# A change to a kernel

A Trainium2 kernel in raw Bass. Each change is traced through the code before it is run; then its result is given, and at the end why.

## The inputs

From the reference program:

~~~python
D_MODEL = 2048
BATCH = 1
SEQ = 256
DEPTH = 2
GRID_W = 64
CTX_LEN = 256
ROPE_THETA = 10000.0
Q_BLOCK = 128
LN_EPS = 1e-6
RMS_EPS = 1e-6
A_HEADS = 8
A_Q_LORA = 768
A_KV_LORA = 512
A_NOPE = 128
A_ROPE = 64
A_V = 128
A_SCALE = (A_NOPE + A_ROPE) ** -0.5
B_HEADS = 8
B_KV_HEADS = 2
B_GROUP = B_HEADS // B_KV_HEADS
B_HEAD_DIM = 128
B_SCALE = B_HEAD_DIM ** -0.5
A_WIDTH = A_HEADS * A_V
B_WIDTH = B_HEADS * B_HEAD_DIM
ATTN_WIDTH = A_WIDTH + B_WIDTH
ATTN_IN = A_Q_LORA + A_KV_LORA + A_ROPE + B_WIDTH + 2 * B_KV_HEADS * B_HEAD_DIM + ATTN_WIDTH
C_EXPAND = 2
C_WIDTH = C_EXPAND * D_MODEL
C_GROUPS = 16
C_GROUP_DIM = C_WIDTH // C_GROUPS
N_EVEN = (DEPTH + 1) // 2
N_ODD = DEPTH // 2
DEEPNORM_ALPHA = (2.0 * DEPTH) ** 0.25
DEEPNORM_BETA = (8.0 * DEPTH) ** -0.25
DEPTH_2 = 1
MIX_WIDTH = D_MODEL
HEAD_DIM = 128
DELTA_WIDTH = MIX_WIDTH // 2
N_DELTA_HEADS = DELTA_WIDTH // HEAD_DIM
DILATED_WIDTH = MIX_WIDTH - DELTA_WIDTH
N_BRANCH = 3
ATTN_BLOCK = 128
def setup_inputs(seed=0):
    out = dict(first_inputs(seed))
    for name, value in second_inputs(seed + 1).items():
        if name != "x":
            out[name + "_2"] = value
    return out
def setup_inputs(seed=0):
    import zlib
    import numpy as np
    out = dict(_drawn_inputs(seed))
    spreads = {}
    factors = {'ctx': 8.0,
     'c_ctx': 4.612,
     'ada_b': 8.0,
     'w_in_attn': 2.682,
     'wq_b': 8.0,
     'q_lora_norm': 8.0,
     'kv_lora_norm': 8.0,
     'wkv_b': 3.773,
     'q_norm_b': 8.0,
     'k_norm_b': 8.0,
     'norm_mix_w_2': 3.936,
     'delta_norm_w_2': 6.729,
     'norm_ffn_w_2': 11.956,
     'norm_final_w_2': 7.927}
    for name, (base, spread) in spreads.items():
        noise = np.random.default_rng([zlib.crc32(name.encode()), seed]).standard_normal(out[name].shape)
        drawn = base * np.exp(spread * noise) if base else spread * noise
        out[name] = __import__('jax').numpy.asarray(drawn.astype(out[name].dtype))
    for name, factor in factors.items():
        out[name] = (out[name] * factor).astype(out[name].dtype)
    return out
~~~

## The kernel

This version passes the check below. Parts that the changes do not touch are left out, as marked.

~~~python
from contextlib import ExitStack
import itertools
import math
import numpy as np
import concourse.bass as bass
from concourse import mybir
F32 = mybir.dt.float32
F32R = mybir.dt.float32r
I32 = mybir.dt.int32
ALU = mybir.AluOpType
ACT = mybir.ActivationFunctionType
AX = mybir.AxisListType
D = 2048
KT = 16
# ... lines 15 to 20 left out
SLAB = 53132
# ... lines 22 to 41 left out
    cols, at, n = {}, [], 0
# ... lines 43 to 49 left out
    return cols, np.ascontiguousarray(np.concatenate(at, axis=1))
def constants():
# ... lines 52 to 65 left out
    first = [("cosA", np.tile(ca, (2, 1))), ("sinA", sign * np.tile(sa, (2, 1))), ("cosB", cb), ("sinB", sign * sb)]
# ... lines 67 to 74 left out
    up = (p[:, None] <= p[None, :]).astype(np.float32)
# ... lines 76 to 87 left out
    return {"base": blocks(base), "first": blocks(first), "fft": blocks(fft), "dil": blocks(dil), "delta": blocks(delta)}
# ... lines 89 to 94 left out
class Linear:
    def __init__(self, name, w, kts, segs, outs, split, rows=0, roll=0, apart=None):
# ... lines 97 to 103 left out
        for i, (m, cols) in enumerate(outs):
# ... lines 105 to 109 left out
        self.us = []
MIXER = [("qkv", 2), ("qkv", 3), ("z", 0), ("z", 1), ("qkv", 0), ("qkv", 1), ("qkv", 4), ("qkv", 5)]
# ... lines 112 to 120 left out
def plan():
# ... lines 122 to 125 left out
    for b in range(8):
        add(("ada", b), ("ada_w", 0), KT, [(512 * b, 512)], [(128, 512)], split=False)
    w = ("w_in_attn", 0)
    add("cq", w, KT, [(0, 768)], full * 6)
    add("qb0", w, KT, [(1344, 512)], full * 4)
    add("ckv", w, KT, [(768, 512)], full * 8)
# ... lines 132 to 142 left out
    for half in range(2):
        for b in range(4):
            add(("fg", half, b), w, KT, [(4096 + 2048 * half + 512 * b, 512)], full * 4, apart="columns")
# ... lines 146 to 152 left out
            add(("d" + x, hf), w, KT, [(base + 1024 * br + 256 * hf, 256) for br in range(3)], full * 6)
    add("ab", w, KT, [(4096, 32)], [(32, T)])
    for name, b in MIXER:
        add((name, b), w, KT, [((3072 if name == "z" else 0) + 512 * b, 512)], full * 4)
    for b in range(4):
        add(("oM", b), ("w_out_2", 0), KT, [(512 * b, 512)], full * 4, roll=8)
    for half in range(2):
        for b in range(11 * half, 11 * half + 11):
            add(("ff", b), ("w_ffn_in_2", 0), KT, [(256 * b, 256), (5632 + 256 * b, 256)], full * 4)
# ... lines 162 to 173 stand in the diff
        if L.name == PAIR[0]:
            order += [(name, n) for n in range(L.n) for name in PAIR]
        elif L.name in (ATT_FIRST[0][0], OUT_FIRST[0][0]):
            order += ATT_FIRST if L.name == ATT_FIRST[0][0] else OUT_FIRST
        elif L.name not in begun and L.name not in (PAIR[1], ATT_FIRST[2][0], OUT_FIRST[2][0]):
            order += [(L.name, n) for n in range(L.n)]
    units = []
    for name, n in order:
        L = lin[name]
        L.us.append(len(units))
        assert len(L.us) == n + 1
        units.append((L, L.cuts[n], L.cuts[n + 1]))
    assert all(len(L.us) == L.n for L in ls)
    return lin, units, head
LIN, UNITS, HEAD = plan()
# ... lines 189 to 192 left out
def pack_units(inputs):
    out = np.empty(OFFSETS[-1], np.float32)
    for u, (L, k0, k1) in enumerate(UNITS):
# ... lines 196 to 201 left out
        if L.apart == "columns":
# ... lines 203 to 205 left out
def pack_later(inputs):
    w = np.asarray(inputs["ada_w"])
    out = np.empty((len(LATER), 8, 128, 1024), np.float32)
    for n, (layer, blk) in enumerate(LATER):
# ... lines 210 to 215 left out
def plan_later():
    steps, ends = {}, {}
    first, n = LIN["ckv"].us[0], 0
    last, fg = LIN[("oA", 2)].us[3], LIN[("fg", 0, 2)].us[0]
    credit = 0.0
    for u in range(first, len(UNITS)):
        if n == 128 or last < u < fg or (n == 96 and u < fg):
            continue
        credit += 96 / (last + 1 - first) if u < fg else 1.0
# ... lines 225 to 233 left out
    assert n == 128 and min(u for u, ns in steps.items() if 96 in ns) >= fg
    return steps, ends
LATER_STEPS, LATER_ENDS = plan_later()
RAW_OF = [u % 6 if u < len(HEAD) - 4 else (u + 2) % SLOTS for u in range(len(UNITS))]
SPLIT = list(itertools.accumulate((L.split for L, _, _ in UNITS), initial=0))
HIGH_OF = [(SPLIT[u] % (4 if u < len(HEAD) - 4 else HIGH)) if UNITS[u][0].split else None for u in range(len(UNITS))]
def before(of):
    last, out = {}, []
    for u, b in enumerate(of):
        out.append(last.get(b) if b is not None else None)
# ... lines 244 to 259 stand in the diff
    def restart(self):
        self.held = {}
    def up(self, sem, *names, by=1):
        self.held[sem] = self.held.get(sem, 0) + by
        for n in names:
            self.value[n] = (sem, self.held[sem])
        return self.handle(sem), by
    def now(self, sem):
        return self.handle(sem), self.held.get(sem, 0)
class Banks:
# ... lines 270 to 274 left out
    def claim(self, ring, name):
        i = self.turn.get(ring, 0)
        self.turn[ring] = i + 1
        b = ring[i % len(ring)]
        before = self.holds.get(b)
        self.holds[b] = name
        self.where[name] = b
        return b, before
# ... lines 283 to 288 stand in the diff
TAIL = (0, 1, 2, 3)
class Blank:
    def then_inc(self, sem, n):
        return self
    def wait_ge(self, sem, n):
        return self
    def dma_start(self, *a, **k):
        return self
# ... lines 297 to 330 left out
def under(first, rates, second):
    for n in rates:
        run_on(first, n)
        run_on(second)
        yield
def program(nc, a, out, cmaps):
    with ExitStack() as ctx:
        made = {}
        def sem(name):
            if name not in made:
                made[name] = ctx.enter_context(nc.semaphore(name))
            return made[name]
        base = -(-nc.sbuf_base // 32) * 32
        ctx.enter_context(nc.sbuf_tensor("slab", [128, SLAB], F32))
# ... lines 345 to 350 left out
        psum = [ctx.enter_context(nc.psum_tensor(f"bank{i}", [128, 512], F32)) for i in range(8)]
        tally, banks = Tally(sem), Banks()
        counting = [True]
        up, now = tally.up, tally.now
        def at(*name):
            if counting[0]:
                return None, 0
            s, v = tally.value[name]
            return sem(s), v
        def ps(*name):
            return psum[banks.where[name]]
        def claim(e, ring, *name):
            b, before = banks.claim(ring, name)
            if before is not None:
                e.wait_ge(*at("out", *before))
            return psum[b]
# ... lines 367 to 374 left out
        class Region:
# ... lines 376 to 385 left out
            def const(self, name):
                cols, width = cmaps[name]
                v = self.take(width)
                named = {k: v[:, c:c + n] for k, (c, n) in cols.items()}
# ... lines 390 to 410 left out
        end, K.at = K.at, acc_at
# ... lines 412 to 429 left out
        xt, ct = R.take(2, D), R.take(2, D)
        R.at = (R.size - UNIT) // 8 * 8
        raw.append((piece(R.base + R.at, UNIT, F32), piece(R.base + R.at, UNIT, F32R)))
        own = R.take(2, 2, 512)
        R.at = mark
        gate, gate_r = R.place(KT, T)
        (cq, cqr), (ckv, ckvr), kpe = R.place(6, T), R.place(4, 512), R.take(512)
# ... lines 437 to 442 left out
        qb, kb, vb = R.take(8, T), R.take(2, 512), R.take(4, T)
# ... lines 444 to 461 left out
        R.at = norm_at
        n1 = norm_place()
        R.at = 0
# ... lines 465 to 479 left out
        R.at = after_H
# ... lines 481 to 487 left out
        mark1, R.at = R.at, mix_at
        Pt, rt = [R.take(4, T)], [R.take(512)]
        assert R.at <= mix_at + 8 * T
        R.at = mark1
# ... lines 492 to 497 left out
        R.at = mark0
# ... lines 499 to 527 left out
        R.at = after_H
# ... lines 529 to 551 left out
        def first_unit(name):
            return LIN[name].us[0]
        att = [(h, qt) for h in list(range(8, 16)) + list(range(8)) for qt in range(2)]
        NATT = len(att)
        def sync_program(e):
            for u, (L, k0, k1) in enumerate(UNITS):
# ... lines 558 to 560 left out
                e.dma_start(unit_view(raw[RAW_OF[u]][0], u), src).then_inc(*up(f"w_slot{RAW_OF[u]}", ("landed", u), by=16))
            for b in (3, 0, 1, 2):
                e.wait_ge(*at("stored row", b))
                e.dma_start(out[0, 0:128, b * 512:(b + 1) * 512], osb[b]).then_inc(*up("out_dma", ("out stored", 0), by=16))
# ... lines 565 to 567 left out
        def pe_unit(e, name, n, held, operands, ready=None):
            L = LIN[name]
            u, k0, k1 = L.us[n], L.cuts[n], L.cuts[n + 1]
            e.wait_ge(*at("lo", u) if L.split else at("landed", u))
            sets = [(q, x) for q, members in enumerate(L.groups) for x in range(len(members))]
            steps = [(kt, q, x) for kt in range(k0, k1) for q, x in sets]
            by_output = n == L.n - 1 and name in ENDS
            if by_output:
                for kt in range(k0, k1):
                    for step in (ready(kt) if ready is not None else []):
                        e.wait_ge(*at(*step))
                steps = [(kt, q, x) for q, x in sets for kt in range(k0, k1)]
            for kt, q, x in steps:
                i, m, off, cols = L.groups[q][x]
                if not by_output and q + x == 0:
                    for step in (ready(kt) if ready is not None else []):
                        e.wait_ge(*at(*step))
                if kt == 0 and x == 0:
                    held[q] = claim(e, LINS, "lin", name, q)
                o = held[q][0:m, off:off + cols]
                first, last = kt == 0 and x == 0, kt == L.kts - 1
                if L.split:
                    hi = unit_cut(high[HIGH_OF[u]][1], u)[:, kt - k0, :]
                    lo = unit_cut(raw[RAW_OF[u]][1], u)[:, kt - k0, :]
                    mm(e, o, *operands(kt, i, hi, 0), first, False)
                    mm(e, o, *operands(kt, i, hi, 1), False, False)
                    ins = mm(e, o, *operands(kt, i, lo, 0), False, last)
                else:
                    w = unit_cut(raw[RAW_OF[u]][0], u)[:, kt - k0, :]
                    ins = mm(e, o, *operands(kt, i, w), first, last)
                names = [("ps", "lin", name, q)] if last and x == len(L.groups[q]) - 1 else []
                if (kt, q, x) == steps[-1]:
                    names.append(("used", u))
                if names:
                    ins.then_inc(*up("pe_linear", *names))
            for blk in LATER_ENDS.get(u, []):
                pe_later_end(e, blk, u)
        def pe_linear(e, name, operands, ready=None, side=None, rate=1):
            held = {}
            for n in range(LIN[name].n):
                pe_unit(e, name, n, held, operands, ready)
                run_on(side, rate[n] if isinstance(rate, list) else rate)
        def pe_pair(e, names, operands, ready):
            held = ({}, {})
            for n in range(LIN[names[0]].n):
                for x, name in enumerate(names):
                    pe_unit(e, name, n, held[x], operands, ready)
        def pe_later_end(e, n, u):
            o = claim(e, SIDE if u < LIN[("oA", 0)].us[0] else SIDE[0:2], "later", n)
            e.wait_ge(*at("later summed", 8 * n + 7))
            turn_four(e, o, lambda j: acc[n % 2][:, j * 128:(j + 1) * 128], "pe_ada", ("ps", "later", n))
        def turn_four(e, o, src, sem_name, *names):
            for j in range(4):
                ins = e.transpose(o[:, j * 128:(j + 1) * 128], src(j), ident)
            return ins.then_inc(*up(sem_name, *names))
        srcs = [ct[:, 0, :], ct[:, 1, :], xt[:, 0, :], xt[:, 1, :]]
        def pe_turn_x(e, tt, g0):
# ... lines 625 to 631 stand in the diff
            w = unit_cut(raw[RAW_OF[u]][0], u)
            if n == 0:
                held[blk] = claim(e, SIDE, "ada", blk)
            e.wait_ge(*at("landed", u))
            for kt in range(4):
                ins = mm(e, held[blk][32 * kt:32 * kt + 32, :], c32[:, 4 * n + kt, :], w[:, kt, :], n == 0, n == 3)
            ins.then_inc(*up("pe_linear", ("used", u), *([("ps", "ada", blk)] if n == 3 else [])))
        def pe_ada_turn(e, blk):
            o = claim(e, SIDE, "adaT", blk)
            e.wait_ge(*at("const base"))
            e.wait_ge(*at("out", "ada", blk))
            for i in range(4):
                ins = mm(e, o[:, 2 * i:2 * i + 2], mrow[:, i * 128:(i + 1) * 128], C["twice"], i == 0, True)
# ... lines 645 to 662 stand in the diff
                if i % 2 == 0:
                    yield
                e.wait_ge(*at("rms sq", name, i))
                mm(e, o[:, 0:n], ones, tmpA[i % 2][:, 0:n], i == 0, i == tiles - 1).then_inc(
                    *up("pe_norm", ("rms mm", name, i), ("ps", "rms", name)))
        def pe_norms_first(e):
            yield from pe_rms_cols(e, "cq", 6, T)
            yield
            yield
            yield from pe_rms_cols(e, "ckv", 4, 512)
            yield
            yield
        def pe_head_rstd(e, name, tiles, tmps):
            o = claim(e, SIDE, "hrs", name)
# ... lines 677 to 682 left out
        def pe_apply(e, name, slot, p, hs):
            e.wait_ge(*at("hrs", name))
            o = claim(e, SIDE, "apply", name, p)
            for x, h in enumerate(hs):
                ins = mm(e, o[:, x * T:(x + 1) * T], spread[0:40, h * 128:(h + 1) * 128], hrr[0:40, slot, :], x == 0, True)
            ins.then_inc(*up("pe_norm", ("ps", "apply", name, p)))
        def pe_qk(e):
            yield from pe_head_rstd(e, "qb", 8, tmpA)
            yield
            yield
            for p in range(5):
                if p < 4:
                    pe_apply(e, "qb", 0, p, (2 * p, 2 * p + 1))
# ... lines 696 to 704 left out
        def pe_attention(e):
            for i in range(NATT + 4):
                if i < NATT:
                    h, qt = att[i]
                    qq = slice(qt * 128, (qt + 1) * 128)
                    if h >= 8:
                        e.wait_ge(*at("roped", ("qb", (h - 8) // 2)))
                        e.wait_ge(*at("roped", ("kb", (h - 8) // 4)))
                        o = claim(e, SIDE, "sc", i)
                        ins = mm(e, o[:, :], qb[:, h - 8, qq], kb[:, (h - 8) // 4, :], True, True)
                    else:
# ... lines 716 to 718 left out
                        o = claim(e, SIDE, "sc", i)
# ... lines 720 to 724 left out
                if 0 <= j < NATT:
                    o = claim(e, SIDE, "tp", j)
# ... lines 727 to 730 left out
                if 0 <= j < NATT and j % 2 == 1:
                    h = att[j][0]
                    o = claim(e, SIDE, "tv", h)
# ... lines 734 to 744 left out
        def pe_norm_totals(e, name, Z):
            o = claim(e, SIDE[0:2], "totals", name)
            e.wait_ge(*at("factors", name))
            mm(e, o[:, 0:8], ones, Z["red"], True, True).then_inc(*up("pe_norm", ("ps", "totals", name)))
        def pe_sums(e, name, b, tmps, Z):
            for q in (2 * b, 2 * b + 1):
                if q == 0:
                    claim(e, (7,), "sums", name)
# ... lines 753 to 755 left out
                for j in range(2):
                    i = 2 * q + j
                    for t in range(2):
                        first, last = i + t == 0, i == KT - 1
                        e.wait_ge(*at(name, "in", i))
                        mm(e, o[:, 8 * t:8 * t + 4], X[:, i, t * 128:(t + 1) * 128], Z["cx"][:, i, :], first, last)
                        ins = mm(e, o[:, 8 * t + 4:8 * t + 6], tmps[q % 2][:, j * T + t * 128:j * T + (t + 1) * 128], Z["cq"][:, i, :],
# ... lines 763 to 765 left out
        def pe_square_sums(e, name, b, tmps):
            for q in (5,) if b == 2 else (6, 7):
                if q == 5:
                    claim(e, (7,), "sums", name)
# ... lines 770 to 779 left out
        def pe_rows(e, name, which, n, Z):
            o = claim(e, SIDE[0:2], "rows", name, which)
# ... lines 782 to 786 left out
        def pe_result(e, b):
            for tt in range(2):
                o = claim(e, SIDE[0:2], "fT", tt, b)
# ... lines 790 to 792 left out
        def plain(kt, i, w, y):
            return w[:, i * 128:(i + 1) * 128], HLT[y][:, kt, :]
        def both(kt, i, w, y):
# ... lines 796 to 1061 left out
        def pe_out_first(e, operands):
            held = {("oM", 0): {}, ("oM", 1): {}}
# ... lines 1064 to 1072 left out
        def tensor_program(e):
# ... lines 1074 to 1079 left out
            pe_linear(e, "kb", both, side=side, rate=2)
            attention = pe_attention(e)
            pe_linear(e, ("gate", 2), plain, side=side, rate=2)
            pe_linear(e, ("gate", 3), plain, side=side, rate=2)
            run_on(side, 99)
            pe_linear(e, ("gate", 0), plain, side=attention, rate=2)
            pe_linear(e, ("gate", 1), plain, side=attention, rate=2)
# ... lines 1087 to 1099 left out
            held = {("oA", 0): {}, ("oA", 1): {}}
            side = itertools.chain(pe_sums(e, "n1", 0, tmpA, n1), pe_sums(e, "n1", 1, tmpA, n1))
            for x, (name, n) in enumerate(ATT_FIRST):
                pe_unit(e, name, n, held[name], of_y, lambda kt: [("y split", (kt + 8) % 16 // 2)] if name[1] == 0 and kt % 2 == 0 else [])
# ... lines 1104 to 1174 left out
        def act_hi(e, upto):
            for u in range(ahead_act[0], min(upto + 1, len(UNITS))):
                if UNITS[u][0].split:
                    e.wait_ge(*at("landed", u))
                    if HIGH_BEFORE[u] is not None:
                        e.wait_ge(*at("used", HIGH_BEFORE[u]))
                    e.copy(unit_view(high[HIGH_OF[u]][1], u), unit_view(raw[RAW_OF[u]][0], u)).then_inc(*up("w_hi", ("hi", u)))
            ahead_act[0] = max(ahead_act[0], upto + 1)
        def act_pair(e, names):
            for n in range(LIN[names[0]].n):
                for name in names:
                    act_hi(e, LIN[name].us[n] + 2)
        def act_units(e, name, side=None, rate=1, upto=len(UNITS)):
            L = LIN[name]
            for n in range(L.n):
                if L.split:
                    act_hi(e, min(L.us[n] + 2, upto))
                run_on(side, rate[n] if isinstance(rate, list) else rate)
        def act_out(e, name, q, dst, src, *names):
            e.wait_ge(*at("ps", "lin", name, q))
            return e.copy(dst, src(ps("lin", name, q))).then_inc(*up("act_out", ("out", "lin", name, q), *names))
        whole = lambda b: b[:, :]
        pair = lambda b: two(b[:, :])
        def act_const(e, name, view):
            e.dma_start(view["all"], a["const_" + name]).then_inc(*up("const_" + name, ("const " + name,), by=16))
        def act_head(e):
            e.dma_start(col, a["columns"]).then_inc(*up("columns", ("columns",), by=16))
            for t in range(2):
                e.dma_start(xt[:, t, :], a["x"][0, t * 128:(t + 1) * 128, :]).then_inc(*up(f"x_in{t}", ("x landed", 2 + t), by=16))
            act_const(e, "base", C)
            e.wait_ge(*at("columns"))
            e.activation(cv[:, :, 0], V("c", 0, 16), ACT.Silu).then_inc(*up("act_head", ("cv0",)))
            e.activation(cv[:, :, 1], V("c_ctx", 0, 16), ACT.Silu).then_inc(*up("act_head", ("cv",)))
# ... lines 1208 to 1222 stand in the diff
            e.wait_ge(*at("ps", "ada", blk))
            e.copy(mrow, ps("ada", blk)[:, :]).then_inc(*up("act_head", ("out", "ada", blk)))
        def act_more_loads(e):
            act_const(e, "first", fc)
            for n, d in enumerate(("fwd", "bwd")):
                e.dma_start(alg[:, 8 * n:8 * n + 8], a[f"a_log_{d}_2"][0, :].partition_broadcast(128)).then_inc(
# ... lines 1229 to 1258 stand in the diff
            e.activation(rs[:, tt, :], mv[:, tt, 1:2], ACT.Sqrt, bias=eps).then_inc(*up("act_head", ("deviation", tt)))
        def act_normalise(e, tt):
            e.wait_ge(*at("scale", tt))
            e.activation(srcs[tt], srcs[tt], ACT.Identity, bias=nb[:, tt, :], scale=rs[:, tt, :]).then_inc(*up("act_head", ("normed", tt)))
        def act_turned(e, tt, g):
            e.wait_ge(*at("ps", "xh", tt, g))
            e.copy((HC, HL)[tt // 2][:, 4 * g:4 * g + 4, (tt % 2) * 128:(tt % 2 + 1) * 128], v4(ps("xh", tt, g)[:, :])).then_inc(
                *up("act_head", ("out", "xh", tt, g)))
        def act_h(e, q):
            e.wait_ge(*at("mod", 0, q))
            e.wait_ge(*at("mod", 0, 4 + q))
            e.wait_ge(*at("out", "xh", 3, 3))
            for x in range(4 * q, 4 * q + 4):
                v = HL[:, x, :]
                e.activation(v, v, ACT.Identity, bias=mod[0][:, x, 0:1], scale=mod[0][:, 16 + x, 0:1]).then_inc(*up("act_h"))
            e.wait_ge(*now("act_h"))
            e.copy(HLhi[:, 4 * q:4 * q + 4, :], HL[:, 4 * q:4 * q + 4, :]).then_inc(*up("act_h", ("h hi", q)))
        def act_hc(e, q):
            e.wait_ge(*at("ctx modulated", q))
            e.copy(HChi[:, 4 * q:4 * q + 4, :], HC[:, 4 * q:4 * q + 4, :]).then_inc(*up("act_h", ("hc hi", q)))
        def act_squares(e, kind, name, tiles, tmps, n):
            for i, v in enumerate(tiles):
# ... lines 1281 to 1285 left out
        def act_rms_cols(e, name, tiles, n, count):
            yield from act_squares(e, "rms", name, tiles, tmpA, n)
            e.wait_ge(*at("ps", "rms", name))
            if name == "ckv":
                e.wait_ge(*at("rms", "cq", 5))
# ... lines 1291 to 1294 left out
        def act_norms_first(e):
            e.wait_ge(*at("out", "lin", "cq", 2))
            yield from act_rms_cols(e, "cq", [cq[:, i, :] for i in range(6)], T, 768)
            e.wait_ge(*at("out", "lin", "ckv", 3))
            yield from act_rms_cols(e, "ckv", [ckv[:, i, :] for i in range(4)], 512, 512)
# ... lines 1300 to 1306 left out
        def act_qk(e):
            e.wait_ge(*at("out", "lin", "qb1", 1))
            yield from act_head_rstd(e, "qb", [qb[:, i, :] for i in range(8)], tmpA, 1.0 / 128)
# ... lines 1310 to 1312 left out
            e.wait_ge(*at("hrs", "qb"))
# ... lines 1314 to 1317 left out
        def act_attention(e):
            for i in range(NATT + 4):
                if i < NATT:
                    scale = A_SCALE if att[i][0] < 8 else B_SCALE
                    if i == 0:
                        e.wait_ge(*at("used", LIN["kb"].us[1]))
# ... lines 1324 to 1350 left out
        def act_squares_added(e, name, b):
            for q in (2 * b, 2 * b + 1):
# ... lines 1353 to 1356 left out
                elif q == 0 and name == "n4":
                    e.wait_ge(*at("n3", "sqmm", 5))
                elif name == "n4":
# ... lines 1360 to 1364 left out
        def act_weighed(e, b):
            act_weigh(e, b, range(4 * b, 4 * b + 4))
            yield
            for tt in range(2):
                e.wait_ge(*at("ps", "fT", tt, b))
                e.copy(osb[4 * tt + b], ps("fT", tt, b)[:, :]).then_inc(*up("act_norm", ("out", "fT", tt, b)))
# ... lines 1371 to 1462 left out
        def act_gates(e):
            e.wait_ge(*at("gates landed"))
# ... lines 1465 to 1551 left out
        def act_delta(e, conv):
            e.wait_ge(*at("used", LIN[MIXER[-1]].us[3]))
# ... lines 1554 to 1577 left out
            first = first_unit(("oM", 0))
# ... lines 1579 to 1596 left out
        def act_ffn(e, b):
# ... lines 1598 to 1605 left out
            if half == 1 and b == 11:
                e.wait_ge(*at("used", LIN[("oX", 0, 3)].us[5]))
            e.copy(acthi[:, i:i + 2, :], act[:, i:i + 2, :]).then_inc(*up("act_ffn", ("act hi", b)))
            yield
        def scalar_program(e):
# ... lines 1611 to 1623 left out
            for x, (v, o, n) in enumerate(((cq, cqhi, 5), (ckv, ckvhi, 3))):
                e.wait_ge(*at("rms", ("cq", "ckv")[x], n))
# ... lines 1626 to 1631 left out
            def gate_out(b):
                for q in range(2):
                    i = 4 * b + 2 * q
                    e.wait_ge(*at("ps", "lin", ("gate", b), q))
                    e.activation(gate[:, i:i + 2, :], pair(ps("lin", ("gate", b), q)), ACT.Silu).then_inc(
# ... lines 1637 to 1659 left out
            e.wait_ge(*at("used", LIN[("wkv", 3)].us[0]))
            e.dma_start(X[:, :, :], a["x_turned"].rearrange("p (a b) -> p a b", a=KT)).then_inc(*up("x_turned", ("x turned",), by=16))
# ... lines 1662 to 1671 left out
            e.dma_start(pos_i, a["positions_2"][0, :].partition_broadcast(32)).then_inc(*up("positions", ("positions",), by=16))
# ... lines 1673 to 1683 left out
            for half in range(2):
                for b in range(4):
# ... lines 1686 to 1689 left out
                    for q in range(2):
                        i = 4 * b + 2 * q
                        if half == 1 and b + q == 0:
                            e.wait_ge(*at("used", LIN[("oF", 0, 3)].us[3]))
                        e.wait_ge(*at("ps", "lin", ("fg", half, b), q))
                        e.activation(fy[:, i:i + 2, :], pair(ps("lin", ("fg", half, b), q)), ACT.Silu).then_inc(
# ... lines 1696 to 1734 left out
            for name, b in MIXER:
                act_units(e, (name, b), side, upto=first_unit(("oM", 0)) - 1)
                for q in range(2):
                    if name == "z":
                        i = 4 * b + 2 * q
                        e.wait_ge(*at("ps", "lin", ("z", b), q))
                        e.activation(z[:, i:i + 2, :], pair(ps("lin", ("z", b), q)), ACT.Silu).then_inc(
                            *up("act_out", ("out", "lin", ("z", b), q)))
# ... lines 1743 to 1748 left out
                    for x in range(2):
                        t = 4 * b + 2 * q + x
                        e.mul(qkv[:, t, :], ps("lin", ("qkv", b), q)[:, x * T:x * T + T], V("conv", 48 + t)).then_inc(*up("act_out"))
                    act_out(e, ("qkv", b), q, cstage[:, n % 4, :], whole)
# ... lines 1753 to 1755 left out
            for name, n in OUT_FIRST:
                act_hi(e, LIN[name].us[n] + 2)
# ... lines 1758 to 1769 left out
            for half in range(2):
                for b in range(11 * half, 11 * half + 11):
                    act_units(e, ("ff", b), side)
                    for q in range(2):
# ... lines 1774 to 1776 left out
                        act_out(e, ("ff", b), q, cst[n % 4][:, :], whole)
# ... lines 1778 to 1793 left out
            for b in (3, 0, 1, 2):
                e.wait_ge(*at("stored row", 4 + b))
                e.dma_start(out[0, 128:256, b * 512:(b + 1) * 512], osb[4 + b]).then_inc(*up("out_dma_act", ("out stored", 1), by=16))
            e.wait_ge(*at("out stored", 1))
        def dve_lo(e, upto):
            for u in range(ahead_dve[0], min(upto + 1, len(UNITS))):
                if UNITS[u][0].split:
                    e.wait_ge(*at("hi", u))
                    e.tensor_tensor(unit_view(raw[RAW_OF[u]][1], u), unit_view(raw[RAW_OF[u]][0], u),
                                    unit_view(high[HIGH_OF[u]][1], u).bitcast(F32), ALU.subtract).then_inc(*up("w_lo", ("lo", u)))
            ahead_dve[0] = max(ahead_dve[0], upto + 1)
        def dve_after(e, u, part=None):
            for n in LATER_STEPS.get(u, [])[0 if part != 1 else 1:1 if part == 0 else None]:
                dve_later(e, n)
            for blk in LATER_ENDS.get(u, []) if part != 1 else []:
                dve_later_end(e, blk)
        def dve_pair(e, names):
            for n in range(LIN[names[0]].n):
                for name in names:
                    dve_lo(e, LIN[name].us[n] + 2)
                    dve_after(e, LIN[name].us[n])
        def dve_units(e, name, side=None, rate=1, upto=len(UNITS)):
            L = LIN[name]
            for n in range(L.n):
                if L.split:
                    dve_lo(e, min(L.us[n] + 2, upto))
                dve_after(e, L.us[n], 0)
                run_on(side, rate[n] if isinstance(rate, list) else rate)
                dve_after(e, L.us[n], 1)
        def dve_later(e, n):
            o = acc[(n // 8) % 2]
            e.wait_ge(*at("own landed", n))
# ... lines 1826 to 1834 left out
        def dve_mod_end(e, layer, blk, n, src, *names):
            bias = V("ada_b", 48 * layer + 4 * blk, 4).unsqueeze(2).to_broadcast([128, 4, n])
            m = mod[layer][:, 4 * blk:4 * blk + 4, 0:n]
            e.tensor_tensor(m, src[:, 0:4 * n].rearrange("p (m n) -> p m n", n=n), bias, ALU.add).then_inc(
                *up("dve_mod", ("mod", layer, blk), *names))
            if 4 <= blk < 8:
                e.wait_ge(*now("dve_mod"))
                e.tensor_scalar(m, m, 1.0, None, ALU.add).then_inc(*up("dve_mod", ("mod", layer, blk)))
# ... lines 1843 to 1849 left out
        def dve_moments(e, tt):
            e.wait_ge(*at("x landed", tt))
            for g in range(4):
                e.bn_stats(st[:, tt, g, :], srcs[tt][:, g * 512:(g + 1) * 512]).then_inc(*up("dve_head"))
            e.wait_ge(*now("dve_head"))
            e.bn_aggr(mv[:, tt, :], st[:, tt, :, :]).then_inc(*up("dve_head", ("moments", tt)))
        def dve_scale(e, tt):
            e.wait_ge(*at("deviation", tt))
            e.reciprocal(rs[:, tt, :], rs[:, tt, :]).then_inc(*up("dve_head"))
# ... lines 1859 to 1887 stand in the diff
            e.tensor_tensor(HLr[:, v, :], HL[:, v, :], HLhi[:, v, :].bitcast(F32), ALU.subtract).then_inc(*up("dve_h", ("h", q)))
        def dve_hc_modulate(e, q):
            e.wait_ge(*at("out", "xh", 1, 3))
            e.wait_ge(*now("dve_mod"))
            for x in range(4 * q, 4 * q + 4):
                v = HC[:, x, :]
                e.tensor_scalar(v, v, mod[0][:, 16 + x, 1:2], mod[0][:, x, 1:2], ALU.mult, ALU.add).then_inc(
                    *up("dve_h", ("ctx modulated", q)))
        def dve_hc(e, q):
            e.wait_ge(*at("hc hi", q))
            v = slice(4 * q, 4 * q + 4)
            e.tensor_tensor(HCr[:, v, :], HC[:, v, :], HChi[:, v, :].bitcast(F32), ALU.subtract).then_inc(*up("dve_h", ("hc", q)))
        def dve_rms_cols(e, name, tiles, n, gain):
# ... lines 1901 to 1906 left out
            for i, v in enumerate(tiles):
                e.scalar_tensor_tensor(v, v, V(gain, i), sqA[:, 0:n], ALU.mult, ALU.mult).then_inc(*up("dve_norm", ("rms", name, i)))
            yield
        def dve_norms_first(e):
            yield from dve_rms_cols(e, "cq", [cq[:, i, :] for i in range(6)], T, "q_lora")
            yield from dve_rms_cols(e, "ckv", [ckv[:, i, :] for i in range(4)], 512, "kv_lora")
# ... lines 1913 to 1924 left out
        def dve_rope(e, name, n, v, cos, sin, source):
# ... lines 1926 to 1929 left out
            e.wait_ge(*at("const first"))
# ... lines 1931 to 1938 left out
        def dve_qk(e):
# ... lines 1940 to 1943 left out
            for x, (v, o, h) in enumerate(((cq, cqr, cqhi), (ckv, ckvr, ckvhi))):
# ... lines 1945 to 1948 left out
            dve_head_rstd(e, "qb", 0)
            yield
            yield
            for p in range(5):
                if p < 4:
                    dve_apply(e, "qb", p, qb[:, 2 * p:2 * p + 2, :], V("qn"))
                if p > 0:
                    dve_rope(e, ("qb", p - 1), 512, qb[:, 2 * p - 2:2 * p, :].rearrange("p a b -> p (a b)"), fc["cosB"], fc["sinB"],
                             ("applied", "qb", p - 1))
# ... lines 1958 to 2001 left out
        def dve_out(e, name, layer, col0, into):
            L = LIN[name]
# ... lines 2004 to 2052 left out
        def dve_norm(e, name, Z, h, layer):
            both, sc = name == "n1", Z["sc"]
# ... lines 2055 to 2185 left out
        def dve_folded(e, blk):
            for i in range(2):
                e.wait_ge(*at("out", "lin", ("fu", blk), i))
            for tt, op in ((0, ALU.add), (1, ALU.subtract)):
                e.tensor_tensor(uf[:, tt, :], ub[:, 0, :], ub[:, 1, :], op).then_inc(*up("dve_dft"))
# ... lines 2191 to 2266 left out
        def dve_gates(e):
            bc = lambda v: v.unsqueeze(1).to_broadcast([128, 2, 16])
            e.wait_ge(*at("gates landed"))
# ... lines 2270 to 2360 left out
        def dve_turned_back(e):
            e.wait_ge(*at("solved"))
            e.wait_ge(*at("used", LIN[MIXER[-1]].us[3]))
# ... lines 2364 to 2404 left out
        def dve_rhs(e, dr, n):
            c, hf = GRP[dr][n]
            e.wait_ge(*at("ps", "kS", dr, n))
            for j in range(4):
# ... lines 2409 to 2411 left out
                by = nbe[:, c, h:h + 1] if dr else necum[:, 0, c, h:h + 1]
                e.scalar_tensor_tensor(dst, ps("kS", dr, n)[:, js], by, old, ALU.mult, ALU.add).then_inc(
                    *up("dve_delta", *([("out", "kS", dr, n), ("rhs", dr, n)] if j == 3 else [])))
        def dve_delta(e, conv):
# ... lines 2416 to 2450 left out
            first = first_unit(("oM", 0))
# ... lines 2452 to 2470 left out
        def dve_ffn(e, b):
# ... lines 2472 to 2481 left out
            if b == 11:
                e.wait_ge(*at("used", LIN[("oX", 0, 3)].us[5]))
# ... lines 2484 to 2595 left out
        def gpsimd_program(e):
            e.memset(X[:, 14:16, :], 0.0).then_inc(*up("pool_head", ("c zero",)))
            for n in range(128):
                if n > 1:
                    e.wait_ge(*at("later summed", n - 2))
                else:
                    e.wait_ge(*at("used", max(u for u in range(len(HEAD) - 4) if RAW_OF[u] == 5)))
# ... lines 2603 to 2621 left out
            us = LIN[MIXER[-1]].us
            e.wait_ge(*at("used", us[2]))
            e.memset(VV[:, 0:24, :], 0.0).then_inc(*up("pool_delta", ("zero",)))
            e.wait_ge(*at("used", us[3]))
# ... lines 2626 to 2680 left out
~~~

## The check

Each version is built for the chip and then run in the instruction-level simulator with its race detector on. The run must end, and the outputs must be finite and agree with the reference within bounds. A version can fail by a data race, a semaphore race, a deadlock, NaN or inf, wrong values, a read of memory that it has not written, or a refusal by the build. The simulator fills memory that was never written with NaN and refuses most reads of bytes that still belong to an earlier tile.

## Change 1, to the kernel above

~~~diff
--- before.py
+++ after.py
@@ -162,12 +162,12 @@
         for b in range(4):
             add(("oX", half, b), ("w_ffn_out_2", 0), 22, [(512 * b, 512)], full * 4, rows=2816 * half)
     lin = {L.name: L for L in ls}
-    head = []
-    for q in range(4):
-        head += [(("ada", b), n) for b in (q, 4 + q) for n in range(4)]
-        for p in ((), (0,), (1,), (2, 3))[q]:
-            head += [("cq", 2 * p), ("cq", 2 * p + 1), ("qb0", p)]
-    head += [("ckv", n) for n in range(4)]
+    first, second, third = ([(("ada", b), n) for n in range(4)] for b in (0, 4, 1))
+    head = first + second + third[:2] + [("cq", 0), third[2], ("cq", 1), third[3]]
+    head += [(("ada", 5), 0), ("qb0", 0)] + [(("ada", 5), n) for n in (1, 2, 3)] + [(("ada", 2), n) for n in range(4)]
+    head += [("cq", 2), (("ada", 6), 0), ("cq", 3)] + [(("ada", 6), n) for n in (1, 2, 3)] + [("qb0", 1)]
+    head += [(("ada", 3), n) for n in range(4)] + [(("ada", 7), 0), ("cq", 4), (("ada", 7), 1), (("ada", 7), 2), ("cq", 5)]
+    head += [(("ada", 7), 3), ("qb0", 2), ("cq", 6), ("cq", 7), ("qb0", 3)] + [("ckv", n) for n in range(4)]
     begun = {name for name, _ in head}
     order = list(head)
     for L in ls:
@@ -244,16 +244,7 @@
         last[b] = u
     return out
 RAW_BEFORE, HIGH_BEFORE = before(RAW_OF), before(HIGH_OF)
-MOMENT_SLOT = {2: 2, 3: 3, 6: 0, 7: 1}
-NORM_SLOT = {5: 2, 6: 3, 10: 0, 11: 1}
-TURN_SLOT = {6: (2, 0), 7: (2, 2), 8: (3, 0), 9: (3, 2), 12: (0, 0), 13: (0, 2), 14: (1, 0), 15: (1, 2)}
-COPY_SLOT = {s + 1: name[1] for s, (name, n) in enumerate(HEAD) if name[0] == "ada" and n == 3}
-ADA_SLOT = {s + (blk != 7): blk for s, blk in COPY_SLOT.items()}
 LAST_BLOCK = dict(zip((4, 1, 5, 2, 6, 3, 7), (0, 4, 1, 5, 2, 6, 3)))
-H_SLOT = {12: 0, 18: 1, 29: 2, 39: 3}
-CTX_SLOT = {20: 0, 23: 1, 32: 2, 40: 3}
-def ahead(s):
-    return 1 if s < 38 else 3 if s < 44 else 2
 class Tally:
     def __init__(self, handle):
         self.handle, self.held, self.value = handle, {}, {}
@@ -283,6 +274,7 @@
 GROUPS = [(0, 1), (1, 1)] + [(i, 2) for i in range(2, 16, 2)]
 NORM_AHEAD = {"n1": (("fg", 0, 0), [3, 5, 6, 8]), "n2": (("dq", 0), [2, 4, 6, 8]), "n3": (("ff", 0), [2, 5])}
 LINS = (0, 1, 2, 3, 4)
+CTXB = (1, 2)
 SIDE = (5, 6, 7)
 ALLB = (0, 1, 2, 3, 4, 5, 6, 7)
 OUTB = (4, 5, 6, 7)
@@ -625,7 +617,7 @@
             e.wait_ge(*at("const base"))
             e.wait_ge(*at("normed", tt))
             for g in (g0, g0 + 1):
-                o = claim(e, LINS, "xh", tt, g)
+                o = claim(e, LINS if tt > 1 else CTXB, "xh", tt, g)
                 turn_four(e, o, lambda j: srcs[tt][:, (4 * g + j) * 128:(4 * g + j + 1) * 128], "pe_head", ("ps", "xh", tt, g))
         def pe_ada_unit(e, blk, n, held):
             u = LIN[("ada", blk)].us[n]
@@ -645,18 +637,63 @@
             ins.then_inc(*up("pe_ada", ("ps", "adaT", blk)))
         def pe_head(e):
             held = {"cq": {}, "qb0": {}, "ckv": {}}
+            def ada(b, *ns):
+                for n in ns:
+                    pe_ada_unit(e, b, n, held)
+            def by_h(name, n):
+                pe_unit(e, name, n, held[name], plain, lambda kt: [("h", kt // 4)])
             e.wait_ge(*at("cv laid"))
-            for s, (name, n) in enumerate(HEAD):
-                if name[0] == "ada":
-                    pe_ada_unit(e, name[1], n, held)
-                elif name == "ckv":
-                    pe_unit(e, name, n, held[name], both, lambda kt: [("hc", kt // 4)] if kt % 4 == 0 else [])
-                else:
-                    pe_unit(e, name, n, held[name], plain, lambda kt: [("h", kt // 4)])
-                if s in TURN_SLOT:
-                    pe_turn_x(e, *TURN_SLOT[s])
-                if s in ADA_SLOT:
-                    pe_ada_turn(e, ADA_SLOT[s])
+            ada(0, 0, 1, 2, 3)
+            pe_turn_x(e, 2, 0)
+            ada(4, 0)
+            pe_turn_x(e, 2, 2)
+            ada(4, 1)
+            pe_ada_turn(e, 0)
+            pe_turn_x(e, 3, 0)
+            ada(4, 2)
+            pe_turn_x(e, 3, 2)
+            ada(4, 3)
+            ada(1, 0)
+            pe_ada_turn(e, 4)
+            ada(1, 1, 2)
+            by_h("cq", 0)
+            ada(1, 3)
+            by_h("cq", 1)
+            pe_turn_x(e, 0, 0)
+            ada(5, 0)
+            pe_ada_turn(e, 1)
+            pe_turn_x(e, 0, 2)
+            ada(5, 1)
+            pe_turn_x(e, 1, 0)
+            pe_turn_x(e, 1, 2)
+            by_h("qb0", 0)
+            ada(5, 2, 3)
+            ada(2, 0)
+            pe_ada_turn(e, 5)
+            ada(2, 1, 2, 3)
+            ada(6, 0)
+            pe_ada_turn(e, 2)
+            by_h("cq", 2)
+            ada(6, 1)
+            by_h("cq", 3)
+            ada(6, 2, 3)
+            ada(3, 0)
+            pe_ada_turn(e, 6)
+            by_h("qb0", 1)
+            ada(3, 1, 2, 3)
+            ada(7, 0)
+            pe_ada_turn(e, 3)
+            ada(7, 1)
+            by_h("cq", 4)
+            ada(7, 2, 3)
+            pe_ada_turn(e, 7)
+            by_h("cq", 5)
+            by_h("qb0", 2)
+            by_h("cq", 6)
+            by_h("cq", 7)
+            by_h("qb0", 3)
+            for n in range(4):
+                pe_unit(e, "ckv", n, held["ckv"], both, lambda kt: [("hc", kt // 4)] if kt % 4 == 0 else [])
         def pe_rms_cols(e, name, tiles, n):
             o = claim(e, SIDE, "rms", name)
             for i in range(tiles):
@@ -1208,15 +1245,56 @@
             e.wait_ge(*now("act_head"))
             e.wait_ge(*at("c zero"))
             e.copy(c32[:, :, 0:2], cv).then_inc(*up("act_head", ("cv laid",)))
-            for s, (name, n) in enumerate(HEAD):
-                late = s >= 38
-                if s in COPY_SLOT:
-                    act_ada_copy(e, COPY_SLOT[s])
-                if not late:
-                    act_hi(e, s + ahead(s))
-                act_head_side(e, s)
-                if late:
-                    act_hi(e, s + ahead(s))
+            act_deviation(e, 2)
+            act_normalise(e, 2)
+            for t in range(2):
+                e.dma_start(ct[:, t, :], a["ctx"][0, t * 128:(t + 1) * 128, :]).then_inc(*up(f"ctx_in{t}", ("x landed", t), by=16))
+            act_deviation(e, 3)
+            act_normalise(e, 3)
+            act_ada_copy(e, 0)
+            for tt in (2, 3):
+                for g in range(4):
+                    act_turned(e, tt, g)
+            act_ada_copy(e, 4)
+            act_h(e, 0)
+            act_hi(e, LIN["cq"].us[0])
+            act_deviation(e, 0)
+            act_normalise(e, 0)
+            act_hi(e, LIN["cq"].us[1])
+            act_ada_copy(e, 1)
+            act_deviation(e, 1)
+            act_normalise(e, 1)
+            act_turned(e, 0, 0)
+            act_turned(e, 0, 1)
+            act_hi(e, LIN["qb0"].us[0])
+            for tt, g in ((0, 2), (0, 3), (1, 0), (1, 1), (1, 2), (1, 3)):
+                act_turned(e, tt, g)
+            act_ada_copy(e, 5)
+            act_hc(e, 0)
+            act_h(e, 1)
+            act_ada_copy(e, 2)
+            act_hi(e, LIN["cq"].us[3])
+            act_ada_copy(e, 6)
+            act_hi(e, LIN["qb0"].us[1])
+            act_hc(e, 1)
+            act_h(e, 2)
+            act_ada_copy(e, 3)
+            act_hi(e, LIN["cq"].us[4])
+            act_hc(e, 2)
+            act_hi(e, LIN["cq"].us[5])
+            act_ada_copy(e, 7)
+            act_hi(e, LIN["qb0"].us[2])
+            act_h(e, 3)
+            act_hi(e, LIN["qb0"].us[3])
+            act_hc(e, 3)
+            act_hi(e, LIN["ckv"].us[0])
+            act_more_loads(e)
+            for q in range(3):
+                act_out(e, "cq", q, cq[:, 2 * q:2 * q + 2, :], pair)
+            for q in range(2):
+                act_out(e, "qb0", q, qb[:, 2 * q:2 * q + 2, :], pair)
+            for u in LIN["ckv"].us:
+                act_hi(e, u + 2)
         def act_ada_copy(e, blk):
             if blk in LAST_BLOCK:
                 e.wait_ge(*at("ps", "adaT", LAST_BLOCK[blk]))
@@ -1229,30 +1307,6 @@
                     *up("gates_in", ("gates landed",), by=16))
                 e.dma_start(dtb[:, 8 * n:8 * n + 8], a[f"dt_bias_{d}_2"][0, :].partition_broadcast(128)).then_inc(
                     *up("gates_in", ("gates landed",), by=16))
-        def act_head_side(e, s):
-            if s == 2:
-                for t in range(2):
-                    e.dma_start(ct[:, t, :], a["ctx"][0, t * 128:(t + 1) * 128, :]).then_inc(*up(f"ctx_in{t}", ("x landed", t), by=16))
-            if s == 36:
-                act_more_loads(e)
-            if s - 1 in TURN_SLOT:
-                tt, g0 = TURN_SLOT[s - 1]
-                for g in (g0, g0 + 1):
-                    act_turned(e, tt, g)
-            if s in NORM_SLOT:
-                act_normalise(e, NORM_SLOT[s])
-            if s - 1 in MOMENT_SLOT:
-                act_deviation(e, MOMENT_SLOT[s - 1])
-            if s == LIN["ckv"].us[0] - 1:
-                for q in range(3):
-                    act_out(e, "cq", q, cq[:, 2 * q:2 * q + 2, :], pair)
-            if s == LIN["ckv"].us[0]:
-                for q in range(2):
-                    act_out(e, "qb0", q, qb[:, 2 * q:2 * q + 2, :], pair)
-            if s in H_SLOT:
-                act_h(e, H_SLOT[s])
-            if s - 1 in CTX_SLOT:
-                act_hc(e, CTX_SLOT[s - 1])
         def act_deviation(e, tt):
             e.wait_ge(*at("moments", tt))
             e.wait_ge(*at("const base"))
@@ -1859,29 +1913,54 @@
             e.wait_ge(*now("dve_head"))
             e.scalar_tensor_tensor(nb[:, tt, :], mv[:, tt, 0:1], -1.0, rs[:, tt, :], ALU.mult, ALU.mult).then_inc(
                 *up("dve_head", ("scale", tt)))
+        def dve_ada_end(e, blk):
+            e.wait_ge(*at("columns"))
+            e.wait_ge(*at("ps", "adaT", blk))
+            dve_mod_end(e, 0, blk, 2, ps("adaT", blk), ("out", "adaT", blk))
         def dve_head(e):
-            for s, (name, n) in enumerate(HEAD):
-                late = s >= 38
-                if not late:
-                    dve_lo(e, s + ahead(s))
-                if s in MOMENT_SLOT:
-                    dve_moments(e, MOMENT_SLOT[s])
-                if s - 2 in MOMENT_SLOT:
-                    dve_scale(e, MOMENT_SLOT[s - 2])
-                if s in ADA_SLOT:
-                    blk = ADA_SLOT[s]
-                    e.wait_ge(*at("columns"))
-                    e.wait_ge(*at("ps", "adaT", blk))
-                    dve_mod_end(e, 0, blk, 2, ps("adaT", blk), ("out", "adaT", blk))
-                if s - 1 in H_SLOT:
-                    dve_h(e, H_SLOT[s - 1])
-                if s in CTX_SLOT:
-                    dve_hc_modulate(e, CTX_SLOT[s])
-                if s - 2 in CTX_SLOT:
-                    dve_hc(e, CTX_SLOT[s - 2])
-                if late:
-                    dve_lo(e, s + ahead(s))
-                dve_after(e, s)
+            dve_moments(e, 2)
+            dve_moments(e, 3)
+            dve_scale(e, 2)
+            dve_scale(e, 3)
+            dve_ada_end(e, 0)
+            dve_moments(e, 0)
+            dve_ada_end(e, 4)
+            dve_h(e, 0)
+            dve_lo(e, LIN["cq"].us[0])
+            dve_scale(e, 0)
+            dve_moments(e, 1)
+            dve_lo(e, LIN["cq"].us[1])
+            dve_scale(e, 1)
+            dve_ada_end(e, 1)
+            dve_lo(e, LIN["qb0"].us[0])
+            dve_hc_modulate(e, 0)
+            dve_ada_end(e, 5)
+            dve_hc(e, 0)
+            dve_h(e, 1)
+            dve_lo(e, LIN["cq"].us[2])
+            dve_ada_end(e, 2)
+            dve_lo(e, LIN["cq"].us[3])
+            dve_hc_modulate(e, 1)
+            dve_ada_end(e, 6)
+            dve_lo(e, LIN["qb0"].us[1])
+            dve_hc(e, 1)
+            dve_h(e, 2)
+            dve_hc_modulate(e, 2)
+            dve_ada_end(e, 3)
+            dve_lo(e, LIN["cq"].us[4])
+            dve_hc(e, 2)
+            dve_lo(e, LIN["cq"].us[5])
+            dve_ada_end(e, 7)
+            dve_lo(e, LIN["qb0"].us[2])
+            dve_h(e, 3)
+            dve_lo(e, LIN["cq"].us[7])
+            dve_hc_modulate(e, 3)
+            dve_lo(e, LIN["qb0"].us[3])
+            dve_hc(e, 3)
+            dve_lo(e, LIN["ckv"].us[0])
+            for u in LIN["ckv"].us:
+                dve_lo(e, u + 2)
+                dve_after(e, u)
         def dve_h(e, q):
             e.wait_ge(*at("h hi", q))
             v = slice(4 * q, 4 * q + 4)
~~~

### Trace

1. Hunks in order.
   - `plan()`: a new `head` order, interleaving ada, cq and qb0 units. This changes unit numbers and so each weight's raw slot, `HIGH_OF` and the weight DMA order.
   - The slot tables and `ahead` are deleted.
   - `CTXB = (1, 2)` is added, and `pe_turn_x` claims it for tt 0 and 1 instead of `LINS`.
   - `pe_head`, the `act_head` body and `dve_head` are unrolled by hand. `act_head_side` is removed and `dve_ada_end` added. Semaphores include `pe_linear`, `pe_head`, `pe_ada`, `act_head`, `act_h`, `dve_mod`, `dve_head`, `dve_h`, `w_hi`, `w_lo`.

2. Unit numbers under the new head.
   - ada0 is 0-3, ada4 4-7, ada1 8, 9, 11, 13; cq0 10, cq1 12.
   - ada5 is 14, 16, 17, 18; qb0.0 15; ada2 19-22; cq2 23; ada6 24, 26, 27, 28; cq3 25; qb0.1 29.
   - ada3 is 30-33; ada7 34, 36, 37, 39; cq4 35; cq5 38; qb0.2 40; cq6 41; cq7 42; qb0.3 43; ckv 44-47.
   - The total is 48, as before (32+8+4+4). Every (name, n) appears once with n ascending per name, so `assert len(L.us) == n + 1` holds and ckv still starts at 44. `LATER_STEPS` also begins at 44, so calling `dve_after` only for ckv loses no step.

3. Does the PE order, which differs from unit order, break the raw ring? PE runs 11 before 10, 13 before 12, 16 before 15, 24 before 23, 26 before 25, 30 before 29, 36 before 35, and 39 before 38. Slots are `u % 6`, so loading u needs unit u-6 used. Unit 11 needs 5, 16 needs 10, 26 needs 20, 30 needs 24, 36 needs 30, and 39 needs 33. The DMAs ahead of each in the queue are 10 (needs 4), 15 (9), 25 (19), 29 (23), 35 (29) and 38 (32). PE issues all of those before the unit that would wait. The sync wait lines are left out, but `RAW_BEFORE` is rebuilt from the new order. No cycle arises here.

4. High slots. Split ordinals are 10:0, 12:1, 15:2, 23:3, 25:0, 29:1, 35:2, 38:3, 40:0, 41:1, 42:2, 43:3. `act_hi` waits `used` of the earlier holder: 25 on 10, 29 on 12, 35 on 15, 38 on 23, 40 on 25, 41 on 29, 42 on 35, 43 on 38. Each `used` follows a PE product that itself waited `lo`, so the DVE read of that high slot is also finished. Ordinal 12 for unit 44 is unchanged.

5. PSUM in the `LINS` ring. The target turns (tt 2, 3) take banks 0,1,2,3,4,0,1,2. cq0 then takes turns 8, 9, 10: banks 3, 4, 0, held open until unit 42. Could a context turn hit an open bank? `CTXB` gives only 1 and 2. Their first claims wait on `("out", "xh", 3, 2)` and `(3, 3)`, because `holds` is keyed by bank across rings. qb0.0 takes turns 11 and 12, banks 1 and 2, and waits on outs of xh(1,2) and xh(1,3). ckv takes 3, 4, 0, 1, whose outs are the `act_out` calls placed before ACT's final loop. The accumulation groups occupy whole separate banks, so `first` cannot clear another group's bits; the Trainium skill's PSUM page makes that clear bank-wide per written quadrant.

6. `SIDE` ring (5, 6, 7): ada0 5, ada4 6, adaT0 7, ada1 5, adaT4 6, ada5 7, adaT1 5, ada2 6, adaT5 7, ada6 5, adaT2 6, ada3 7, adaT6 5, ada7 6, adaT3 7, adaT7 6. Each claim waits on a holder whose copy or mod end comes earlier in the chain. For example, ada5 waits on adaT0's out, and ada7 on adaT2's. `mrow` is overwritten in order 0,4,1,5,2,6,3,7, matching `LAST_BLOCK`, so each copy waits for the previous transpose to finish.

7. First cross-engine trips. DVE moments 2, 3; ACT deviation 2; DVE scale 2; ACT normalise 2, deviation 3; DVE scale 3; ACT normalise 3, copy 0. PE stops at adaT0 until copy 0, then at bank 0 until turned(2,0); both are reachable. ACT `act_h(0)` needs mod 0 and mod 4. DVE does ada_end 0, moments 0, ada_end 4, and PE issues adaT4 after copy 4. Then hi 10, lo 10, cq0.
   - DVE `scale(0)` needs deviation 0, after hi 10 on ACT; ACT normalise 0 needs scale 0; DVE lo 12 needs hi 12, after normalise 0; DVE scale 1 needs deviation 1, which follows copy 1.
   - Copy 1 needs ada1.3, which on PE follows only cq0. It does not need cq1 or lo 12. That closes.

8. Middle trip. PE: turn(0,0), ada5.0, adaT1, turn(0,2), ada5.1, turn(1,0), turn(1,2), qb0.0. ACT turned(0,0) and (0,1) precede hi 15; hi 15 needs unit 9 used. DVE lo 15 follows ada_end 1, and adaT1 precedes qb0.0. `dve_hc_modulate(0)` waits out xh(1,3). ACT reaches that without DVE, then takes copy 5, whose last two PE units sit after qb0.0; lo 15 is already issued before the modulate. `act_hc(0)` has its modulate ahead of ada_end 5. `act_hi(25)` covers 23 and 25: landed 25 needs ada2.0 used, already issued. cq2 needs h 1 and lo 23, and DVE has `dve_h(1)` then lo 23 behind ada_end 5.

9. Last trip. PE: ada3, ada7.0, adaT3, ada7.1, cq4, ada7.2, ada7.3, adaT7, cq5. DVE ada_end 3, lo 35, hc 2, lo 38, ada_end 7, lo 40, h 3, lo 41 and 42. ACT copy 3, hi 35, hc 2, hi 38, copy 7, hi 40, h 3, hi 41-43, hc 3, hi 44. DVE lo 38 needs hi 38, which needs unit 32 landed-side reuse and unit 23 used. copy 7 needs cq4, which needs lo 35. hc_modulate 2 precedes ACT's `act_hc(2)`. hc_modulate 3 needs only lo 42 before it, and ACT has issued hi 43 by then. No loop closes.

10. Data order. Every unrolled helper keeps its own waits: `act_h` on both mods and xh(3,3), `dve_h` on h hi, `dve_hc_modulate` on `now("dve_mod")` after its own blocks (block pairs 0/4, 1/5, 2/6, 3/7 all precede it), and `dve_scale` on deviation. cq k-tiles, two per unit, ask h 0 for cq0-1, h 1 for cq2-3, h 2 for cq4-5, h 3 for cq6-7. `act_more_loads` only moves later on ACT. gpsimd's slot 5 wait still names unit 41, after which slot 5 has no head user.

11. Removing eight claims from `LINS` rotates later linear banks by two (17 turns instead of 25 after ckv, modulo 5). Would a later ring such as `OUTB` meet an open group? `holds` is per bank, so each claim still waits; whether such a wait could close a cycle lies in left-out PE lines. No printed line shows one.

12. Forecast: the riskiest new accesses are the context transposes while cq groups are open, closed by `LINS if tt > 1 else CTXB` together with the per-bank `before` wait. Residual risk is the rotated banks later. The version is expected to pass.

Verdict before the run: it passes the check (chance of passing: 77 in 100).

### Result

The version passed the check. It also gave the right result on a Trainium2 chip.

## Why change 1 passed

A near version deadlocked:

~~~text
DeadlockException: Deadlock detected!
simulate(): machine quiescent with 7 timeline(s) still parked — deadlock:
  Core 0: DVE waits for ACT, ACT waits for DVE.
  Core 0: DVE is stuck at I-26491 (Reciprocal, kernel.py:1912): act_head (Sem112) is 17 and must be >= 18. ACT I-23343 (Activation, kernel.py:1313) would add 1, but comes 8 instructions after I-23332, where ACT is stuck; 18 more instructions would add to it.
  Core 0: ACT is stuck at I-23332 (EventSemaphore, just before kernel.py:1327): dve_mod (Sem135) is 1 and must be >= 3. DVE I-26496 (TensorTensor, kernel.py:1892) would add 1, but comes 3 instructions after I-26491, where DVE is stuck; 42 more instructions would add to it.
[cut]
~~~

From that version to this one:

~~~diff
--- before.py
+++ after.py
@@ -1925,11 +1925,11 @@
             dve_ada_end(e, 0)
             dve_moments(e, 0)
-            dve_scale(e, 0)
             dve_ada_end(e, 4)
             dve_h(e, 0)
             dve_lo(e, LIN["cq"].us[0])
+            dve_scale(e, 0)
             dve_moments(e, 1)
+            dve_lo(e, LIN["cq"].us[1])
             dve_scale(e, 1)
-            dve_lo(e, LIN["cq"].us[1])
             dve_ada_end(e, 1)
             dve_lo(e, LIN["qb0"].us[0])
~~~

It holds because `dve_head` finishes block 4 before it waits for deviation 0. On ACT, `act_h(e, 0)` stands before `act_deviation(e, 0)` and waits on `("mod", 0, 0)` and `("mod", 0, 4)`. On DVE, `dve_ada_end(e, 4)`, `dve_h(e, 0)` and `dve_lo(e, LIN["cq"].us[0])` all come before `dve_scale(e, 0)`.

The near version put `dve_scale(e, 0)` before `dve_ada_end(e, 4)`. Its Reciprocal I-26491 waits for `act_head` 18, the deviation, while ACT at I-23332 waits for `dve_mod` 3. Block 0 gives one increment. Block 4 gives two through `if 4 <= blk < 8`, making 3, so the value 1 shows that only block 0 had finished. Each engine then waits for an instruction that stands behind the other's blocked wait.

The near version also had `dve_scale(e, 1)` before `dve_lo(e, LIN["cq"].us[1])`. By the code this closes no cycle: deviation 1 follows copy 1, which needs `ada(1, 3)`, and PE issues that before the second cq unit (not run alone).

The deciding rule comes from the code and the message: a blocked wait holds back everything later in that engine's program, so two engines' orders must agree on each exchange. The run on the chip also gave the right result.

The trace in hindsight. Step 7 decided it: it lists `ada_end 4` ahead of the scale and puts deviation 0 behind `act_h(0)`, though it never names the swap that would close the loop.

Step 6 is false at "adaT7 6". It is the sixteenth `SIDE` claim, index 15, so bank 5, and it waits on adaT6's out, which is earlier on DVE. Step 9 is false at "ACT has issued hi 43 by then": lo 42 shows only that hi 42 was done, and `dve_hc_modulate(e, 3)` does not need hi 43.

Step 3 leaned on left-out sync waits, step 10 on left-out cuts. Step 11's rotation by two recounts (17 against 25 turns) but rested on left-out PE lines. The pass settles those doubts for this order.

To carry over. When per-slot schedules are unrolled into separate hand-written orders for ACT and DVE, check for each wait that the producer's instruction stands before any wait of its own engine that depends on the waiting engine's later work. Here that is block 4's mod end against the scale for deviation 0.
